# A change to a kernel

A Trainium2 kernel in Tile. Each change is traced through the code before it is run; then its result is given, and at the end why.

## The inputs

From the reference program:

~~~python
D_MODEL = 2048
BATCH = 1
SEQ = 512
DEPTH = 1
MIX_WIDTH = D_MODEL
HG_DK = 128
HG_DV = 128
HG_HEADS = (MIX_WIDTH // 2) // HG_DV
HG_K = HG_HEADS * HG_DK
HG_V = HG_HEADS * HG_DV
GDN_DK = 128
GDN_DV = 128
GDN_HEADS = (MIX_WIDTH - HG_V) // GDN_DV
GDN_K = GDN_HEADS * GDN_DK
GDN_V = GDN_HEADS * GDN_DV
CONV_W = 4
CHUNK = 64
D_FF = 4 * D_MODEL
N_DIR = 2
EPS = 1e-6
IN_SPLITS = (HG_K, HG_K, HG_K, HG_V, HG_V,
             GDN_K, GDN_K, GDN_V, GDN_V,
             N_DIR * GDN_HEADS, N_DIR * GDN_HEADS)
IN_COLS = sum(IN_SPLITS)
kernel_name = "hymba_style_hgrn2_gated_deltanet_encoder_layer"
_first_inputs = setup_inputs
_narrow_inputs = setup_inputs
~~~

The reference program's inputs, by name, type and shape:

~~~text
x: float32 [1, 512, 2048]
norm1_w: float32 [1, 2048]
w_in: float32 [1, 2048, 9248]
hg_lb_logits_fwd: float32 [2, 1024]
hg_lb_logits_bwd: float32 [2, 1024]
hg_norm_w: float32 [1, 128]
gdn_conv_w: float32 [1, 4, 3072]
gdn_a_log: float32 [1, 2, 8]
gdn_dt_bias: float32 [1, 2, 8]
gdn_norm_w: float32 [1, 128]
w_out: float32 [1, 2048, 2048]
norm2_w: float32 [1, 2048]
w_mlp_in: float32 [1, 2048, 8192]
w_mlp_out: float32 [1, 8192, 2048]
final_norm_w: float32 [2048]
~~~

## The kernel

This version passes the check below. Parts that the changes do not touch are left out, as marked.

~~~python
from contextlib import ExitStack
import concourse.bass as bass
from concourse import mybir
from concourse._compat import with_exitstack
from concourse.masks import make_identity
F32 = mybir.dt.float32
F32R = mybir.dt.float32r
I32 = mybir.dt.int32
AF = mybir.ActivationFunctionType
ALU = mybir.AluOpType
AX = mybir.AxisListType
PSUM = bass.MemoryType.PSUM
DRAM = bass.MemoryType.DRAM
P = 128
T = 512
NT = T // P
D = 2048
KT = D // P
FF = 4 * D
HD = 128
NH = 8
EPS = 1e-6
BIG = 1e30
DK_SCALE = HD ** -0.5
HQ, HFF, HFB, HI, HG, GQ, GK, GV, GZ, GB = (i * 1024 for i in range(10))
@with_exitstack
def encoder_layer_kernel(ctx, tc, x, norm1_w, w_in, lb_fwd, lb_bwd, hg_norm_w, conv_w,
# ... lines 28 to 30 left out
    act, dve, pool, pe, sp = nc.scalar, nc.vector, nc.gpsimd, nc.tensor, nc.sync
    x = x[0]
    w_in, w_out, w_mlp_in, w_mlp_out = w_in[0], w_out[0], w_mlp_in[0], w_mlp_out[0]
    out = out[0]
    def show(name, ap):
        if dbg and name in dbg:
            sp.dma_start(dbg[name], ap)
    const = ctx.enter_context(tc.tile_pool(name="const", bufs=1))
    big = ctx.enter_context(tc.tile_pool(name="big", bufs=1))
    wp = ctx.enter_context(tc.tile_pool(name="wp", bufs=1))
    small = ctx.enter_context(tc.tile_pool(name="small", bufs=2))
    psp = ctx.enter_context(tc.tile_pool(name="psp", bufs=2, space=PSUM))
    psm = ctx.enter_context(tc.tile_pool(name="psm", bufs=6, space=PSUM))
    dram = ctx.enter_context(tc.tile_pool(name="dram", bufs=1, space=DRAM))
    RAW_BUFS, HL_BUFS = 3, 3
    SUB_RATE = 1000.0
    def bank(name):
        return psm.tile([P, 512], F32, tag="mx", name=name)
    def pbank(name):
        return psp.tile([P, 512], F32, tag="pj", name=name)
    def split(raw, name):
        wh = wp.tile([P, 1024], F32R, tag="wh", name="wh_" + name, bufs=HL_BUFS)
        wl = wp.tile([P, 1024], F32R, tag="wl", name="wl_" + name, bufs=HL_BUFS)
        act.activation(wh, raw, AF.Copy)
        dve.tensor_tensor(wl, raw, wh.bitcast(F32), ALU.subtract)
        return wh, wl
    def load_cols(w, k0, c0, name):
        with tc.high_priority():
            raw = wp.tile([P, 1024], F32, tag="raw", name="raw_" + name, bufs=RAW_BUFS)
            sp.dma_start(raw.rearrange("p (k c) -> p k c", c=P),
                         w[k0 * P:(k0 + 8) * P, c0:c0 + P].rearrange("(k p) c -> p k c", p=P))
            wh, wl = split(raw, name)
        return wh.rearrange("p (k c) -> p k c", c=P), wl.rearrange("p (k c) -> p k c", c=P)
    def load_rows(w, k0, c0, name):
        with tc.high_priority():
            raw = wp.tile([P, 1024], F32, tag="raw", name="raw_" + name, bufs=RAW_BUFS)
            sp.dma_start(raw.rearrange("p (k c) -> p k c", c=512),
                         w[k0 * P:(k0 + 2) * P, c0:c0 + 512].rearrange("(k p) c -> p k c", p=P))
            wh, wl = split(raw, name)
        return wh.rearrange("p (k c) -> p k c", c=512), wl.rearrange("p (k c) -> p k c", c=512)
    def mm3(ps, ah, al, bh, bl, start, stop):
        pe.matmul(ps, ah, bh, start=start, stop=False)
        pe.matmul(ps, ah, bl, start=False, stop=False)
        return pe.matmul(ps, al, bh, start=False, stop=stop)
    def project(w, c0, rh, rl, name, width=P):
        ps = pbank("pj_" + name)
        for half in range(2):
            if width == P:
                wh, wl = load_cols(w, half * 8, c0, f"{name}_{half}")
            else:
                with tc.high_priority():
                    raw = wp.tile([P, 1024], F32, tag="raw", name=f"raw_{name}_{half}", bufs=RAW_BUFS)
                    rv = raw.rearrange("p (k c) -> p k c", c=P)
                    pool.memset(rv, 0.0)
                    sp.dma_start(rv[:, :, 0:width],
                                 w[half * 1024:(half + 1) * 1024, c0:c0 + width].rearrange("(k p) c -> p k c", p=P))
                    wh, wl = split(raw, f"{name}_{half}")
                wh = wh.rearrange("p (k c) -> p k c", c=P)
                wl = wl.rearrange("p (k c) -> p k c", c=P)
            for quarter in range(2):
                for j in range(quarter * 4, quarter * 4 + 4):
                    k = half * 8 + j
                    mm3(ps, wh[:, j], wl[:, j], rh[:, k], rl[:, k], k == 0, k == KT - 1)
                yield ps
    ident = const.tile([P, P], F32, name="ident")
    make_identity(nc, ident)
    eps_c = const.tile([P, 1], F32, name="eps_c")
    dve.memset(eps_c, EPS)
    mhalf = const.tile([P, 1], F32, name="mhalf")
    dve.memset(mhalf, -0.5)
    phalf = const.tile([P, 1], F32, name="phalf")
    dve.memset(phalf, 0.5)
    vec = const.tile([P, 66], F32, name="vec")
    N1, N2, LBF, LBB, HGN, GDN = 0, 16, 32, 48, 64, 65
    ph1 = ExitStack()
    c1 = ph1.enter_context(tc.tile_pool(name="c1", bufs=1))
    wk = ph1.enter_context(tc.tile_pool(name="wk", bufs=1))
    WK_BUFS = 20
    def work(name):
        return wk.tile([P, 512], F32, tag="w", name=name, bufs=WK_BUFS)
    def v4(ap):
        return ap.rearrange("p (n t) -> p n t", t=P)
    convc = c1.tile([P, 96], F32, name="convc")
    lbc = c1.tile([P, 4, 8], F32, name="lbc")
    def small_vectors():
        rows = work("vrows")
        sp.dma_start(rows[0:16, 0:P], norm1_w[0].rearrange("(k p) -> k p", p=P))
        sp.dma_start(rows[16:32, 0:P], norm2_w[0].rearrange("(k p) -> k p", p=P))
        sp.dma_start(rows[32:48, 0:P], lb_fwd.rearrange("r (k p) -> (r k) p", p=P))
        sp.dma_start(rows[48:64, 0:P], lb_bwd.rearrange("r (k p) -> (r k) p", p=P))
        sp.dma_start(rows[64:65, 0:P], hg_norm_w)
        sp.dma_start(rows[65:66, 0:P], gdn_norm_w)
        sp.dma_start(rows[0:96, P:2 * P], conv_w[0].rearrange("w (k p) -> (w k) p", p=P))
        pv = bank("pvec")
        pe.transpose(out=pv[:, 0:66], in_=rows[0:66, 0:P], identity=ident[0:66, 0:66])
        pe.transpose(out=pv[:, 128:224], in_=rows[0:96, P:2 * P], identity=ident[0:96, 0:96])
        dve.tensor_copy(vec, pv[:, 0:66])
        dve.tensor_copy(convc, pv[:, 128:224])
    def lower_bounds():
        mx = small.tile([P, 8], F32, name="lbmx")
        e0 = small.tile([P, 8], F32, name="lbe0")
        e1 = small.tile([P, 8], F32, name="lbe1")
        for d, base in ((0, LBF), (1, LBB)):
            l0, l1 = vec[:, base:base + 8], vec[:, base + 8:base + 16]
            dve.tensor_tensor(mx, l0, l1, ALU.max)
            dve.tensor_tensor(e0, l0, mx, ALU.subtract)
            dve.tensor_tensor(e1, l1, mx, ALU.subtract)
            act.activation(e0, e0, AF.Exp)
            act.activation(e1, e1, AF.Exp)
            dve.tensor_tensor(e1, e0, e1, ALU.add)
            dve.reciprocal(e1, e1)
            dve.tensor_tensor(lbc[:, 2 * d], e0, e1, ALU.mult)
            dve.tensor_scalar(lbc[:, 2 * d + 1], lbc[:, 2 * d], -1.0, 1.0, ALU.mult, ALU.add)
    hh = big.tile([P, KT, T], F32R, tag="A0", name="hh")
    hl = big.tile([P, KT, T], F32R, tag="A1", name="hl")
    def rms_scale(ss, n, width, name, post=None):
        r = small.tile([P, n], F32, name="rs_" + name, tag=f"rs{n}", bufs=4)
        dve.tensor_scalar(r, ss, 1.0 / width, EPS, ALU.mult, ALU.add)
        pool.tensor_tensor(r, r, mhalf.to_broadcast([P, n]), ALU.pow)
        return r
    def first_norm():
        xs = []
        xb = [big.tile([P, 2, D], F32, tag=tg, name="x_" + tg) for tg in ("B00", "B10")]
        for t in range(NT):
            xt = xb[t // 2][:, t % 2]
            sp.dma_start(xt, x[t * P:(t + 1) * P, :])
            xs.append(xt)
        for t in range(NT):
            ss = small.tile([P, 4], F32, name=f"ss1_{t}", tag="ss1")
            for q in range(4):
                junk = work(f"sq_{t}_{q}")
                act.activation(junk, xs[t][:, q * 512:(q + 1) * 512], AF.Square, accum_out=ss[:, q:q + 1])
            s1 = small.tile([P, 1], F32, name=f"s1_{t}", tag="s1")
            dve.tensor_reduce(s1, ss, AX.X, ALU.add)
            r = rms_scale(s1, 1, D, f"n1_{t}")
            dve.tensor_scalar(xs[t], xs[t], r, None, ALU.mult)
        for k in range(KT):
            ps = bank(f"tr1_{k}")
            for t in range(NT):
                pe.transpose(out=ps[:, t * P:(t + 1) * P], in_=xs[t][:, k * P:(k + 1) * P], identity=ident)
            act.activation(hh[:, k], ps, AF.Copy, scale=vec[:, N1 + k:N1 + k + 1])
            dve.scalar_tensor_tensor(hl[:, k], ps, vec[:, N1 + k:N1 + k + 1], hh[:, k].bitcast(F32),
                                     ALU.mult, ALU.subtract)
    ctx.enter_context(tc.manual_schedule(engines={mybir.EngineType.PE}))
    small_vectors()
    first_norm()
    lower_bounds()
    show("hh", hh.bitcast(F32).rearrange("p k t -> p (k t)"))
    tris = v4(work("tris"))
    up, lo, zero = tris[:, 0], tris[:, 1], tris[:, 2]
    upi = c1.tile([P, P], I32, name="upi")
    loi = c1.tile([P, P], I32, name="loi")
    neg_up = c1.tile([P, P], F32, name="neg_up")
    neg_lo = c1.tile([P, P], F32, name="neg_lo")
    pos_lo = c1.tile([P, P], F32, name="pos_lo")
    rst = c1.tile([P, T], F32, name="rst")
    def tri(dst, src, fill, lower, strict=False):
        s = -1 if lower else 1
        pool.affine_select(dst, src, pattern=[[s, P]], compare_op=ALU.is_gt if strict else ALU.is_ge,
                           fill=fill, base=0, channel_multiplier=-s)
    one = c1.tile([P, P], F32, name="one")
    def masks():
        pool.memset(one, 1.0)
        pool.memset(zero, 0.0)
        tri(up, one, 0.0, False)
        tri(lo, one, 0.0, True)
        dve.tensor_copy(upi, up)
        dve.tensor_copy(loi, lo)
        tri(neg_up, zero, -BIG, False)
        tri(neg_lo, zero, -BIG, True)
        tri(pos_lo, zero, BIG, True)
        pool.memset(rst, 1.0)
        pool.memset(rst[:, 0:T:32], 0.0)
    masks()
    CF64, CF128, WBF, SFX, CB64, CB128, WAB, PFX, TOTF, TOTB = range(10)
    beta = c1.tile([P, NT, 16], F32, name="beta")
    cum = c1.tile([P, 10, NT, 8], F32, name="cum")
    gdec = c1.tile([P, 6, NT, 8], F32, name="gdec")
    EGF, EGB, KSF, KSB, DLF, DLB = range(6)
    gc_rows = dram.tile([16, T], F32, name="gc_rows")
    def decays():
        yield "ba"
        pba = banks_of.pop("ba")
        ba = work("ba")
        act.activation(ba[0:32, :], pba[0:32, :], AF.Copy)
        yield 1
        pn = bank("pban")
        for n in range(NT):
            pe.transpose(out=pn[:, n * 32:(n + 1) * 32], in_=ba[0:32, n * P:(n + 1) * P],
                         identity=ident[0:32, 0:32])
        nat = pn[:, 0:128].rearrange("p (n c) -> p n c", c=32)
        act.activation(beta, nat[:, :, 0:16], AF.Sigmoid)
        dtb = small.tile([P, 16], F32, name="dtb")
        nal = small.tile([P, 16], F32, name="nal")
        sp.dma_start(dtb, dt_bias.rearrange("o d h -> o (d h)").to_broadcast([P, 16]))
        sp.dma_start(nal, a_log.rearrange("o d h -> o (d h)").to_broadcast([P, 16]))
        ebase = small.tile([P, 1], F32, name="ebase")
# ... lines 228 to 230 left out
        t5 = tw[:, 0:5 * 64].rearrange("p (i n c) -> p i n c", i=5, c=16)
        xa, e, s, s2, acc = (t5[:, i] for i in range(5))
        b16 = dtb.unsqueeze(1).to_broadcast([P, NT, 16])
        dve.tensor_tensor(xa, nat[:, :, 16:32], b16, ALU.add)
        dve.tensor_scalar(e, xa, -1.0, None, ALU.mult)
        dve.tensor_tensor(e, e, xa, ALU.min)
        act.activation(e, e, AF.Exp)
        dve.tensor_scalar(s, e, 2.0, None, ALU.add)
        dve.reciprocal(s, s)
        dve.tensor_tensor(s, e, s, ALU.mult)
        dve.tensor_tensor(s2, s, s, ALU.mult)
        dve.tensor_scalar(acc, s2, 1.0 / 17, 1.0 / 15, ALU.mult, ALU.add)
        for c in (13, 11, 9, 7, 5, 3, 1):
            dve.tensor_tensor(acc, acc, s2, ALU.mult)
            dve.tensor_scalar(acc, acc, 1.0 / c, None, ALU.add)
        dve.tensor_tensor(acc, acc, s, ALU.mult)
        dve.tensor_scalar(xa, xa, 0.0, None, ALU.max)
        dve.scalar_tensor_tensor(acc, acc, 2.0, xa, ALU.mult, ALU.add)
        dve.tensor_scalar(nal, nal, -1.0, None, ALU.mult)
        g = c1.tile([P, NT, 16], F32, name="g")
        dve.tensor_tensor(g, acc, nal.unsqueeze(1).to_broadcast([P, NT, 16]), ALU.mult)
        show("beta", beta.rearrange("p n c -> p (n c)"))
        show("g", g.rearrange("p n c -> p (n c)"))
        yield 2
        cw = [work("cm0"), work("cm1")]
        cm = [v4(cw[0])[:, i] for i in range(4)] + [v4(cw[1])[:, i] for i in range(4)]
        upb, lob, wbf, wab, ups, los = cm[:6]
        pool.tensor_copy(upb, up)
        pool.memset(upb[0:64, 64:128], 0.0)
        pool.tensor_copy(lob, lo)
        pool.memset(lob[64:128, 0:64], 0.0)
        tri(los, one, 0.0, True, strict=True)
        tri(ups, one, 0.0, False, strict=True)
# ... lines 264 to 266 left out
        pool.tensor_scalar(wab[64:128, 64:128], ups[64:128, 64:128], -1.0, None, ALU.mult)
        pc = bank("pcum")
        for i, (m, d) in enumerate(((upb, 0), (up, 0), (wbf, 0), (los, 0), (lob, 1), (lo, 1), (wab, 1),
                                    (ups, 1), (one, 0), (one, 1))):
            pe.matmul(pc[:, i * 32:(i + 1) * 32], m, g[:, :, d * 8:(d + 1) * 8], start=True, stop=True)
# ... lines 272 to 274 left out
        for d, m in ((0, upb), (1, lob)):
            pr = bank(f"prow{d}")
            for n in range(NT):
                pe.matmul(pr[0:8, n * P:(n + 1) * P], g[:, n, d * 8:(d + 1) * 8], m, start=True, stop=True)
            rw = work(f"rowsb{d}")
            act.activation(rw[0:8, :], pr[0:8, :], AF.Copy)
            sp.dma_start(gc_rows[d * 8:(d + 1) * 8, :], rw[0:8, :])
        show("cum", cum.rearrange("p i n h -> p (i n h)"))
        yield 0
    def conv_silu(ps, ch, name):
        y = work("cv_" + name)
        w = [convc[:, 24 * j + ch:24 * j + ch + 1] for j in range(4)]
        act.activation(y, ps, AF.Copy, scale=w[2])
        dve.scalar_tensor_tensor(y[:, 2:T], ps[:, 0:T - 2], w[0], y[:, 2:T], ALU.mult, ALU.add)
        dve.scalar_tensor_tensor(y[:, 1:T], ps[:, 0:T - 1], w[1], y[:, 1:T], ALU.mult, ALU.add)
        dve.scalar_tensor_tensor(y[:, 0:T - 1], ps[:, 1:T], w[3], y[:, 0:T - 1], ALU.mult, ALU.add)
        act.activation(y, y, AF.Silu)
        return y
    k_sp = dram.tile([NH, P, T], F32, name="k_sp")
    m_sp = dram.tile([P, 64, 64], F32, name="m_sp")
    c_sp = dram.tile([2, NH, NT, 64, 64], F32, name="c_sp")
    x_sp = dram.tile([P, 64, 64], F32, name="x_sp")
    xt_sp = dram.tile([P, 64, 64], F32, name="xt_sp")
    ccol = c1.tile([P, 2, NT, 8], F32, name="ccol")
    ssk = c1.tile([P, NT, 8], F32, name="ssk")
    def bcast_rows(d, h, name):
        gb = work(name)
        sp.dma_start(gb, gc_rows[d * 8 + h:d * 8 + h + 1, :].to_broadcast([P, T]))
        return gb
    def decay_matrix(gb, wa, wb, mask, sign, h):
        for n in range(NT):
            for half, w in ((0, wa), (1, wb)):
                c = n * P + half * 64
                dve.scalar_tensor_tensor(gb[:, c:c + 64], gb[:, c:c + 64], cum[:, w, n, h:h + 1],
                                         mask[:, half * 64:half * 64 + 64], ALU.subtract, ALU.add)
        act.activation(gb, gb, AF.Exp, scale=sign)
    def delta_first(h):
        yield f"gk{h}"
        k = conv_silu(banks_of.pop(f"gk{h}"), NH + h, f"k{h}")
        sp.dma_start(k_sp[h], k)
        gbs = [bcast_rows(d, h, f"gb1_{d}_{h}") for d in range(2)]
        decay_matrix(gbs[0], CF128, CF64, pos_lo, -1.0, h)
        decay_matrix(gbs[1], WAB, CB64, neg_lo, 1.0, h)
        yield 2
        G = bank(f"G{h}")
        for n in range(NT):
            c = slice(n * P, (n + 1) * P)
            pe.matmul(G[:, c], k[:, c], k[:, c], start=True, stop=True)
        junk = work(f"junk{h}")
        for n in range(NT):
            c = slice(n * P, (n + 1) * P)
            dve.scalar_tensor_tensor(junk[:, c], G[:, c], 1.0, ident, ALU.mult, ALU.mult,
                                     accum_out=ssk[:, n, h:h + 1])
        rk2 = small.tile([P, NT], F32, name=f"rk2_{h}", tag="rk2")
        dve.tensor_scalar(rk2, ssk[:, :, h], EPS, None, ALU.add)
        dve.reciprocal(rk2, rk2)
        nck = small.tile([P, 2, NT], F32, name=f"nck_{h}", tag="nck")
        for d in range(2):
            dve.tensor_tensor(ccol[:, d, :, h], beta[:, :, d * 8 + h], rk2, ALU.mult)
            dve.tensor_scalar(nck[:, d], ccol[:, d, :, h], -1.0, None, ALU.mult)
        for d in range(2):
            gb = gbs[d]
            for n in range(NT):
                c = slice(n * P, (n + 1) * P)
                dve.scalar_tensor_tensor(gb[:, c], G[:, c], nck[:, d, n:n + 1], gb[:, c], ALU.mult, ALU.mult)
            p0 = d * 64 + h * 8
            g4 = v4(gb)
            for a in range(2):
                r = slice(a * 64, a * 64 + 64)
                sp.dma_start(m_sp[p0 + a:p0 + 8:2].rearrange("n r c -> r n c"), g4[r, :, r])
            sp.dma_start(c_sp[d, h].rearrange("n r c -> r n c"), g4[64:128, :, 0:64])
        yield 0
    def substitution():
        Y = big.tile([P, 64, 64], F32, tag="B10", name="Y")
        prod = wk.tile([P, 1024], F32, name="prod")
        with tc.high_priority():
            sp.dma_start(Y[0:64], m_sp[0:64])
            sp.dma_start(Y[64:128], m_sp[64:128])
# ... lines 353 to 361 left out
        for q in range(8):
            xt = work(f"xt{q}")
            xv = xt.rearrange("p (c r) -> p c r", r=64)
            act.activation(xv, Y[:, :, q * 8:(q + 1) * 8].rearrange("p r c -> p c r"), AF.Copy)
            sp.dma_start(xt_sp[:, q * 8:(q + 1) * 8, :], xv)
        yield 0
    mixh = big.tile([P, NH, T], F32, tag="B00", name="mixh")
    def head_norm(o, qcol, wcol, dst, name):
        o4 = v4(o)
        ss = small.tile([P, NT], F32, name="oss_" + name, tag="oss")
        on = work("on_" + name)
        for n in range(NT):
            act.activation(v4(on)[:, n], o4[:, n], AF.Square, accum_out=ss[:, n:n + 1])
        r = small.tile([P, NT], F32, name="orr_" + name, tag="orr")
        if qcol is None:
            dve.tensor_scalar(r, ss, DK_SCALE * DK_SCALE / HD, EPS, ALU.mult, ALU.add)
            pool.tensor_tensor(r, r, mhalf.to_broadcast([P, NT]), ALU.pow)
            dve.tensor_scalar(r, r, DK_SCALE, None, ALU.mult)
        else:
            dve.tensor_tensor(r, qcol, qcol, ALU.mult)
            dve.tensor_tensor(r, r, ss, ALU.mult)
            dve.tensor_scalar(r, r, 1.0 / HD, EPS, ALU.mult, ALU.add)
            pool.tensor_tensor(r, r, mhalf.to_broadcast([P, NT]), ALU.pow)
            dve.tensor_tensor(r, r, qcol, ALU.mult)
        dve.tensor_tensor(v4(on), o4, r.unsqueeze(2).to_broadcast([P, NT, P]), ALU.mult)
        yield 3
        act.activation(dst, transpose4(on, "on_" + name), AF.Copy, scale=wcol)
    def transpose4(src, name):
        pt = bank("tr_" + name)
        for n in range(NT):
            pe.transpose(out=pt[:, n * P:(n + 1) * P], in_=src[:, n * P:(n + 1) * P], identity=ident)
        return pt
    amf = c1.tile([P, NT, P], F32, name="amf")
    amb = c1.tile([P, NT, P], F32, name="amb")
    pool.memset(amf, 0.0)
    pool.memset(amb, 0.0)
    def b32(ap):
        return ap.rearrange("p (b j) -> p b j", j=32)
    def pairs(ap, j):
        return ap.rearrange("p (m two j) -> p m two j", two=2, j=j)
    class Direction:
        pass
    def hgrn_gates(h, d, pf, q):
        lbv, oml = lbc[:, 2 * d, h:h + 1], lbc[:, 2 * d + 1, h:h + 1]
        s1, s2 = work(f"s1_{d}_{h}"), work(f"s2_{d}_{h}")
        act.activation(s1, pf, AF.Sigmoid)
        act.activation(s2, pf, AF.Sigmoid, scale=-1.0)
        act.activation(s1, s1, AF.Ln, scale=oml, bias=lbv)
        c, cr, cl = work(f"c_{d}_{h}"), work(f"cr_{d}_{h}"), work(f"cl_{d}_{h}")
        if d == 0:
            dve.tensor_tensor_scan(c, rst, s1, 0.0, ALU.mult, ALU.add)
        else:
            dve.tensor_tensor_scan(c[:, ::-1], rst, s1[:, ::-1], 0.0, ALU.mult, ALU.add)
        ref = 15 if d == 0 else 16
        last = 31 if d == 0 else 0
        c32 = b32(c)
        dve.tensor_tensor(b32(cr), c32, c32[:, :, ref:ref + 1].to_broadcast([P, 16, 32]), ALU.subtract)
        dve.tensor_tensor(b32(cl), c32, c32[:, :, last:last + 1].to_broadcast([P, 16, 32]), ALU.subtract)
        r = Direction()
        r.d = d
        r.first, r.second = (0, 1) if d == 0 else (1, 0)
        r.dl32 = small.tile([P, 16], F32, name=f"dl32_{d}_{h}", tag="dl32", bufs=4)
        act.activation(s1, cr, AF.Exp)
        act.activation(cr, cr, AF.Exp, scale=-1.0)
        act.activation(cl, cl, AF.Exp, scale=-1.0)
# ... lines 427 to 432 left out
        r.qp, r.kp, r.qi, r.ks = s1, cr, c, cl
        return r
    def hgrn_extend(h, r, size, dl, name):
        n = T // (2 * size)
        dl2 = dl.rearrange("p (m two) -> p m two", two=2)
        qv, kv = pairs(r.qi, size), pairs(r.ks, size)
        dve.tensor_tensor(qv[:, :, r.second], qv[:, :, r.second],
                          dl2[:, :, r.first:r.first + 1].to_broadcast([P, n, size]), ALU.mult)
        dve.tensor_tensor(kv[:, :, r.first], kv[:, :, r.first],
                          dl2[:, :, r.second:r.second + 1].to_broadcast([P, n, size]), ALU.mult)
        out_dl = small.tile([P, n], F32, name=f"{name}_{r.d}_{h}", tag=name, bufs=4)
        dve.tensor_tensor(out_dl, dl2[:, :, 0], dl2[:, :, 1], ALU.mult)
        return out_dl
    def hgrn_scores_32(h, r):
        r.A = bank(f"A_{r.d}_{h}")
        for n in range(NT):
            b = n * P
            pe.matmul(r.A[:, b:b + P], r.kp[:, b:b + P], r.qp[:, b:b + P], start=True, stop=True)
            for a in range(2):
                s0, t0 = 64 * a + 32 * r.first, 64 * a + 32 * r.second
                pe.matmul(r.A[s0:s0 + 32, b + t0:b + t0 + 32], r.ks[:, b + s0:b + s0 + 32],
                          r.qi[:, b + t0:b + t0 + 32], start=True, stop=True)
        r.dl64 = hgrn_extend(h, r, 32, r.dl32, "dl64")
    def hgrn_scores_64(h, r):
        s0, t0 = 64 * r.first, 64 * r.second
        for n in range(NT):
            b = n * P
            pe.matmul(r.A[s0:s0 + 64, b + t0:b + t0 + 64], r.ks[:, b + s0:b + s0 + 64],
                      r.qi[:, b + t0:b + t0 + 64], start=True, stop=True)
        dve.copy_predicated((amf, amb)[r.d], (upi, loi)[r.d].unsqueeze(1).to_broadcast([P, NT, P]), v4(r.A))
        r.dl128 = hgrn_extend(h, r, 64, r.dl64, "dl128")
    def hgrn_states(h, r, v):
        KV = bank(f"KV_{r.d}_{h}")
# ... lines 466 to 478 left out
    def hgrn_keys(h, r):
        kps = transpose4(r.ks, f"ks_{r.d}_{h}")
        r.kn = work(f"kn_{r.d}_{h}")
        act.activation(r.kn, kps, AF.Copy)
# ... lines 483 to 509 left out
        at = work(f"at{h}")
# ... lines 511 to 528 left out
    def delta_second(h):
        k = work(f"kr{h}")
        sp.dma_start(k, k_sp[h])
        tf = wk.tile([P, NT, P], F32, name=f"tf{h}", tag="tf", bufs=2)
        tb = wk.tile([P, NT, P], F32, name=f"tb{h}", tag="tb", bufs=2)
        pool.memset(tf[64:128, :, 0:64], 0.0)
        pool.memset(tb[0:64, :, 64:128], 0.0)
        ex = wk.tile([P, NT, 64], F32, name=f"ex{h}", tag="ex", bufs=1)
        cc = wk.tile([P, 2, NT, 64], F32, name=f"cc{h}", tag="cc", bufs=1)
# ... lines 538 to 565 left out
        cols = small.tile([P, 6, NT], F32, name=f"cols{h}", tag="cols")
# ... lines 567 to 583 left out
        vT = conv_silu(banks_of.pop(f"gv{h}"), 2 * NH + h, f"v{h}")
        Pt = bank(f"Pt{h}")
        for n in range(NT):
            c = slice(n * P, (n + 1) * P)
# ... lines 588 to 590 left out
        q2 = work(f"q2{h}")
        act.activation(q2, q, AF.Square)
        yield 2
        pss = bank(f"pss{h}")
        for n in range(NT):
            pe.matmul(pss[:, n:n + 1], q2[:, n * P:(n + 1) * P], one[:, 0:1], start=True, stop=True)
# ... lines 597 to 603 left out
        yield 1
        o = bank(f"go{h}")
        stb = [bank(f"st{d}_{h}") for d in range(2)]
        oi = [work(f"oi{d}_{h}") for d in range(2)]
        S = [None, None]
        for i in range(NT):
            R, V, cs = [None, None], [None, None], [None, None]
            for d in range(2):
                n = i if d == 0 else NT - 1 - i
                c = cs[d] = slice(n * P, (n + 1) * P)
                st, rv = stb[d], (rvf, rvb)[d]
# ... lines 615 to 619 left out
                R[d] = wk.tile([P, P], F32, name=f"R{d}_{i}_{h}", tag="R", bufs=3)
                dve.scalar_tensor_tensor(R[d], st[:, 0:128], (cef, ceb)[d][:, n:n + 1], rv[:, c],
                                         ALU.mult, ALU.add)
                act.activation(oi[d][:, c], st[:, 128:256], AF.Copy,
                               scale=gdec[:, (EGF, EGB)[d], n, h:h + 1])
            if i > 0:
                yield 1
            for d in range(2):
                n = i if d == 0 else NT - 1 - i
                pe.matmul(stb[d][:, 256:384], (tf, tb)[d][:, n], R[d], start=True, stop=True)
                V[d] = wk.tile([P, P], F32, name=f"V{d}_{i}_{h}", tag="V", bufs=3)
                act.activation(V[d], stb[d][:, 256:384], AF.Copy, scale=1.0 if d == 0 else cb[:, n:n + 1])
            yield 1
            if i < NT - 1:
                for d in range(2):
                    n = i if d == 0 else NT - 1 - i
                    st = stb[d]
                    pe.matmul(st[:, 384:512], (ksf, ksb)[d][:, cs[d]], V[d], start=True, stop=True)
                    Sn = wk.tile([P, P], F32, name=f"S{d}_{i}_{h}", tag="S", bufs=5)
                    if i == 0:
                        dve.tensor_copy(Sn, st[:, 384:512])
                    else:
                        dve.scalar_tensor_tensor(Sn, S[d], gdec[:, (DLF, DLB)[d], n, h:h + 1], st[:, 384:512],
                                                 ALU.mult, ALU.add)
                    S[d] = Sn
            for d in range(2):
                pe.matmul(o[:, cs[d]], (df, db)[d][:, cs[d]], V[d], start=(i == 0 and d == 0), stop=True,
                          skip_group_check=True)
            if i < NT - 1:
                yield 1
        osb = work(f"osb{h}")
        dve.tensor_tensor(osb[:, 128:512], o[:, 128:512], oi[0][:, 128:512], ALU.add)
        act.activation(osb[:, 0:128], o[:, 0:128], AF.Copy)
        dve.tensor_tensor(osb[:, 0:384], osb[:, 0:384], oi[1][:, 0:384], ALU.add)
        yield from head_norm(osb, rq, vec[:, GDN:GDN + 1], mix["g"][:, h], f"gd{h}")
        yield 0
    def gate(name, dst):
        yield name
        pz = banks_of.pop(name)
        s = work("gt_" + name)
        act.activation(s, pz, AF.Silu)
        yield ("head", name)
        dve.tensor_tensor(dst(), dst(), s, ALU.mult)
        yield 0
    banks_of, done, mix = {}, set(), {}
    running = []
    class Job:
        def __init__(self, gen, name):
            self.gen, self.name, self.wait, self.need = gen, name, 0, None
        def step(self):
            if self.need is not None:
                if self.need not in done:
                    return True
                self.need = None
            elif self.wait > 0:
                self.wait -= 1
                if self.wait > 0:
                    return True
            y = next(self.gen, None)
            if y is None or y == 0:
                done.add(("end", self.name))
                return False
            if isinstance(y, int):
                self.wait = y
            else:
                self.need = y if isinstance(y, str) else ("end", GATED[y[1]])
                if self.need in done:
                    return self.step()
            return True
    def advance():
        for job in list(running):
            if not job.step():
                running.remove(job)
    def start(gen, name):
        job = Job(gen, name)
        running.append(job)
        if not job.step():
            running.remove(job)
    def column_tile(name, c0, width=P):
        for i, ps in enumerate(project(w_in, c0, hh, hl, name, width)):
            if i == 3:
                banks_of[name] = ps
                done.add(name)
            if steps_after is not None:
                steps_after()
            advance()
    GATED = {}
    for h in range(NH):
        GATED[f"gg{h}"] = f"hgrn{h}"
        GATED[f"gz{h}"] = f"delta{h}"
    steps_after = None
    start(decays(), "decays")
    column_tile("ba", GB, 32)
    for h in range(NH):
        start(delta_first(h), f"first{h}")
        column_tile(f"gk{h}", GK + h * P)
    sub = substitution()
    budget = [0.0]
    def substitute():
        budget[0] += SUB_RATE
        while budget[0] > 0:
            c = next(sub, None)
            if c is None:
                return
            budget[0] -= c
    for h in range(NH):
        start(hgrn_head(h), f"hgrn{h}")
        for nm, c0 in (("hq", HQ), ("hff", HFF), ("hfb", HFB), ("hi", HI)):
            column_tile(f"{nm}{h}", c0 + h * P)
            if h == 0 and nm == "hq":
                steps_after = substitute
    for _ in sub:
        pass
    steps_after = None
    mix["g"] = big.tile([P, NH, T], F32, tag="B10", name="mixg")
    gates = [(f"gg{h}", HG + h * P, lambda h=h: mixh[:, h]) for h in range(NH)]
    gates += [(f"gz{h}", GZ + h * P, lambda h=h: mix["g"][:, h]) for h in range(NH)]
    LATE = 5
    def one_gate():
        nm, c0, dst = gates.pop(0)
        start(gate(nm, dst), nm)
        column_tile(nm, c0)
    early = len(gates) - LATE
    for h in range(NH):
        start(delta_second(h), f"delta{h}")
        column_tile(f"gq{h}", GQ + h * P)
        column_tile(f"gv{h}", GV + h * P)
        while early > 0 and len(gates) - LATE > early * (NH - 1 - h) // NH:
            one_gate()
    while gates:
        one_gate()
    while running:
        advance()
    show("oh", mixh.rearrange("p k t -> p (k t)"))
    show("og", mix["g"].rearrange("p k t -> p (k t)"))
    mh = big.tile([P, KT, T], F32R, tag="A0", name="mh")
    ml = big.tile([P, KT, T], F32R, tag="A1", name="ml")
    for k in range(KT):
        src = mixh[:, k] if k < NH else mix["g"][:, k - NH]
        act.activation(mh[:, k], src, AF.Copy)
        dve.tensor_tensor(ml[:, k], src, mh[:, k].bitcast(F32), ALU.subtract)
    ph1.close()
    ph2 = ctx.enter_context(tc.tile_pool(name="ph2", bufs=1))
    h2h = ph2.tile([P, KT, T], F32R, name="h2h")
    h2l = ph2.tile([P, KT, T], F32R, name="h2l")
    x2 = [big.tile([P, 2, D], F32, tag=tg, name="x2_" + tg) for tg in ("B00", "B10")]
    def x2v(t, g):
        return x2[t // 2][:, t % 2, g * 512:(g + 1) * 512]
    ss2 = const.tile([P, NT, 4], F32, name="ss2")
    ss3 = const.tile([P, NT, 4], F32, name="ss3")
    r2 = const.tile([P, NT], F32, name="r2")
    def h2_tiles(g):
        for j in range(4):
            k = g * 4 + j
            pt = bank(f"tr2_{k}")
            for t in range(NT):
                pe.transpose(out=pt[:, t * P:(t + 1) * P], in_=x2v(t, g)[:, j * P:(j + 1) * P], identity=ident)
            act.activation(h2h[:, k], pt, AF.Copy, scale=vec[:, N2 + k:N2 + k + 1])
            dve.scalar_tensor_tensor(h2l[:, k], pt, vec[:, N2 + k:N2 + k + 1], h2h[:, k].bitcast(F32),
                                     ALU.mult, ALU.subtract)
    for g in range(4):
        banks = [bank(f"wo_{g}_{t}") for t in range(NT)]
        for kk in range(KT // 2):
            wh, wl = load_rows(w_out, kk * 2, g * 512, f"wo{g}_{kk}")
            for j in range(2):
                k = kk * 2 + j
                for t in range(NT):
                    mm3(banks[t], mh[:, k, t * P:(t + 1) * P], ml[:, k, t * P:(t + 1) * P], wh[:, j], wl[:, j],
                        k == 0, k == KT - 1)
            if g > 0 and kk == 1:
                h2_tiles(g - 1)
        for t in range(NT):
            xr = ph2.tile([P, 512], F32, tag="xr", name=f"xr_{g}_{t}", bufs=2)
            sp.dma_start(xr, x[t * P:(t + 1) * P, g * 512:(g + 1) * 512])
            dve.tensor_tensor(x2v(t, g), xr, banks[t], ALU.add)
            jk = ph2.tile([P, 512], F32, tag="xr", name=f"jk_{g}_{t}", bufs=2)
            act.activation(jk, x2v(t, g), AF.Square, accum_out=ss2[:, t, g:g + 1])
    for t in range(NT):
        show(f"x2_{t}", x2[t // 2][:, t % 2])
    dve.tensor_reduce(r2, ss2, AX.X, ALU.add)
    dve.tensor_scalar(r2, r2, 1.0 / D, EPS, ALU.mult, ALU.add)
    dve.reciprocal(r2, r2)
    FB = 8
    NB = FF // (FB * P)
    def hidden(hid, f, pa, name):
        rl = ph2.tile([P, T], F32, tag="rl", name="rl" + name, bufs=2)
        act.activation(rl, pa, AF.Relu)
        dve.tensor_tensor(rl, rl, rl, ALU.mult)
        act.activation(hid[:, 0, f], rl, AF.Copy)
        dve.tensor_tensor(hid[:, 1, f], rl, hid[:, 0, f].bitcast(F32), ALU.subtract)
    def finish(fb, g, t, ps):
        dve.scalar_tensor_tensor(x2v(t, g), ps, r2[:, t:t + 1], x2v(t, g), ALU.mult, ALU.add)
        if fb == NB - 1:
            jk = ph2.tile([P, 512], F32, tag="xr", name=f"jk3_{g}_{t}", bufs=2)
            act.activation(jk, x2v(t, g), AF.Square, accum_out=ss3[:, t, g:g + 1])
    def last_norm(t):
        s3 = small.tile([P, 1], F32, name=f"s3_{t}", tag="s3")
        dve.tensor_reduce(s3, ss3[:, t], AX.X, ALU.add)
        r = rms_scale(s3, 1, D, f"n3_{t}")
        for i in range(2):
            xv = x2[t // 2][:, t % 2, i * 1024:(i + 1) * 1024]
            dve.scalar_tensor_tensor(xv, xv, r, fw[i], ALU.mult, ALU.mult)
            sp.dma_start(out[t * P:(t + 1) * P, i * 1024:(i + 1) * 1024], xv)
    def hid_mm(ps, hid, f, t, wh, wl):
        c = slice(t * P, (t + 1) * P)
        mm3(ps, hid[:, 0, f, c], hid[:, 1, f, c], wh, wl, f == 0, f == FB - 1)
    for fb in range(NB):
        hid = big.tile([P, 2, FB, T], F32R, tag=f"A{fb % 2}", name=f"hid{fb}")
        tiles = [project(w_mlp_in, (fb * FB + f) * P, h2h, h2l, f"mi{fb}_{f}") for f in range(FB)]
        if fb == 0:
            for _ in range(3):
                next(tiles[0])
            h2_tiles(3)
            for _ in range(2):
                next(tiles[1])
        for f in range(FB):
            for pa in tiles[f]:
                pass
            hidden(hid, f, pa, f"{fb}_{f}")
        for g in range(4):
            if fb == NB - 1 and g == 3:
                break
            banks = [bank(f"mo{fb}_{g}_{t}") for t in range(NT)]
            for kk in range(FB // 2):
                wh, wl = load_rows(w_mlp_out, fb * FB + kk * 2, g * 512, f"mo{fb}_{g}_{kk}")
                for j in range(2):
                    for t in range(NT):
                        hid_mm(banks[t], hid, kk * 2 + j, t, wh[:, j], wl[:, j])
            for t in range(NT):
                finish(fb, g, t, banks[t])
    wlast = big.tile([P, 2, FB, 512], F32R, tag=f"A{NB % 2}", name="wlast")
    for kk in range(FB // 2):
        k0 = (NB - 1) * FB + kk * 2
        raw = wp.tile([P, 1024], F32, tag="raw", name=f"raw_last{kk}", bufs=RAW_BUFS)
        sp.dma_start(raw.rearrange("p (k c) -> p k c", c=512),
                     w_mlp_out[k0 * P:(k0 + 2) * P, 1536:2048].rearrange("(k p) c -> p k c", p=P))
        dst = wlast[:, :, kk * 2:kk * 2 + 2].rearrange("p s k c -> p s (k c)")
        act.activation(dst[:, 0], raw, AF.Copy)
        dve.tensor_tensor(dst[:, 1], raw, dst[:, 0].bitcast(F32), ALU.subtract)
    fw = [wp.tile([P, 1024], F32, tag="raw", name=f"fw{i}", bufs=RAW_BUFS) for i in range(2)]
    for i in range(2):
        sp.dma_start(fw[i], final_norm_w[i * 1024:(i + 1) * 1024].unsqueeze(0).to_broadcast([P, 1024]))
    for t in range(NT):
        ps = bank(f"last{t}")
        for f in range(FB):
            hid_mm(ps, hid, f, t, wlast[:, 0, f], wlast[:, 1, f])
        finish(NB - 1, 3, t, ps)
        last_norm(t)
_INS = ['x', 'norm1_w', 'w_in', 'hg_lb_logits_fwd', 'hg_lb_logits_bwd', 'hg_norm_w', 'gdn_conv_w',
        'gdn_a_log', 'gdn_dt_bias', 'gdn_norm_w', 'w_out', 'norm2_w', 'w_mlp_in', 'w_mlp_out', 'final_norm_w']
_OUTS = [((1, 512, 2048), 'float32')]
def kernel(**inputs):
# ... lines 872 to 878 left out
    for name in _INS:
        a = _np.ascontiguousarray(inputs[name])
        arrays[f"in_{name}_dram"] = a
        args.append(nc.dram_tensor(f"in_{name}_dram", a.shape, _mybir.dt.from_np(a.dtype), kind="ExternalInput").ap())
    for i, (shape, dtype) in enumerate(_OUTS):
        dt = _mybir.dt.from_np(_np.dtype(dtype))
        args.append(nc.dram_tensor(f"out_{i}_dram", shape, dt, kind="ExternalOutput").ap())
    with _tile.TileContext(nc) as tc:
        encoder_layer_kernel(tc, *args)
    r = _run(nc, [arrays], core_ids=[0])
    got = tuple(r.results[0][f"out_{i}_dram"] for i in range(len(_OUTS)))
    return got[0]
~~~

## The check

Each version is built for the chip and then run in the instruction-level simulator with its race detector on. The run must end, and the outputs must be finite and agree with the reference within bounds. A version can fail by a data race, a semaphore race, a deadlock, NaN or inf, wrong values, a read of memory that it has not written, or a refusal by the build. The simulator fills memory that was never written with NaN and refuses most reads of bytes that still belong to an earlier tile. Tile gives a tile its slot at its first write; tiles of one tag take their slots in the order in which the code first writes them, while other ready work may be reordered; a deadlock over slots is found when the kernel is built.

## Change 1, to the kernel above

~~~diff
--- before.py
+++ after.py
@@ -43,7 +43,7 @@
     psm = ctx.enter_context(tc.tile_pool(name="psm", bufs=6, space=PSUM))
     dram = ctx.enter_context(tc.tile_pool(name="dram", bufs=1, space=DRAM))
     RAW_BUFS, HL_BUFS = 3, 3
-    SUB_RATE = 1000.0
+    SUB_RATE = 800.0
     def bank(name):
         return psm.tile([P, 512], F32, tag="mx", name=name)
     def pbank(name):
@@ -72,7 +72,7 @@
         pe.matmul(ps, ah, bh, start=start, stop=False)
         pe.matmul(ps, ah, bl, start=False, stop=False)
         return pe.matmul(ps, al, bh, start=False, stop=stop)
-    def project(w, c0, rh, rl, name, width=P):
+    def project(w, c0, rh, rl, name, width=P, between=None):
         ps = pbank("pj_" + name)
         for half in range(2):
             if width == P:
@@ -90,8 +90,16 @@
             for quarter in range(2):
                 for j in range(quarter * 4, quarter * 4 + 4):
                     k = half * 8 + j
+                    if between is not None:
+                        between(k)
                     mm3(ps, wh[:, j], wl[:, j], rh[:, k], rl[:, k], k == 0, k == KT - 1)
                 yield ps
+    x_in = [big.tile([P, 2, D], F32, tag=tg, name="x_" + tg) for tg in ("B00", "B10")]
+    xs = [x_in[t // 2][:, t % 2] for t in range(NT)]
+    with tc.high_priority():
+        for t in range(NT):
+            for i in range(2):
+                sp.dma_start(xs[t][:, i * 1024:(i + 1) * 1024], x[t * P:(t + 1) * P, i * 1024:(i + 1) * 1024])
     ident = const.tile([P, P], F32, name="ident")
     make_identity(nc, ident)
     eps_c = const.tile([P, 1], F32, name="eps_c")
@@ -148,34 +156,33 @@
         dve.tensor_scalar(r, ss, 1.0 / width, EPS, ALU.mult, ALU.add)
         pool.tensor_tensor(r, r, mhalf.to_broadcast([P, n]), ALU.pow)
         return r
-    def first_norm():
-        xs = []
-        xb = [big.tile([P, 2, D], F32, tag=tg, name="x_" + tg) for tg in ("B00", "B10")]
-        for t in range(NT):
-            xt = xb[t // 2][:, t % 2]
-            sp.dma_start(xt, x[t * P:(t + 1) * P, :])
-            xs.append(xt)
+    def row_norms():
         for t in range(NT):
             ss = small.tile([P, 4], F32, name=f"ss1_{t}", tag="ss1")
             for q in range(4):
                 junk = work(f"sq_{t}_{q}")
-                act.activation(junk, xs[t][:, q * 512:(q + 1) * 512], AF.Square, accum_out=ss[:, q:q + 1])
+                xq = xs[t][:, q * 512:(q + 1) * 512]
+                if q % 2 == 0:
+                    act.activation(junk, xq, AF.Square, accum_out=ss[:, q:q + 1])
+                else:
+                    dve.scalar_tensor_tensor(junk, xq, 1.0, xq, ALU.mult, ALU.mult, accum_out=ss[:, q:q + 1])
             s1 = small.tile([P, 1], F32, name=f"s1_{t}", tag="s1")
             dve.tensor_reduce(s1, ss, AX.X, ALU.add)
             r = rms_scale(s1, 1, D, f"n1_{t}")
             dve.tensor_scalar(xs[t], xs[t], r, None, ALU.mult)
-        for k in range(KT):
-            ps = bank(f"tr1_{k}")
-            for t in range(NT):
+    def h_transposes(ks):
+        bs = [bank(f"tr1_{k}") for k in ks]
+        for t in range(NT):
+            for k, ps in zip(ks, bs):
                 pe.transpose(out=ps[:, t * P:(t + 1) * P], in_=xs[t][:, k * P:(k + 1) * P], identity=ident)
+        for k, ps in zip(ks, bs):
             act.activation(hh[:, k], ps, AF.Copy, scale=vec[:, N1 + k:N1 + k + 1])
             dve.scalar_tensor_tensor(hl[:, k], ps, vec[:, N1 + k:N1 + k + 1], hh[:, k].bitcast(F32),
                                      ALU.mult, ALU.subtract)
     ctx.enter_context(tc.manual_schedule(engines={mybir.EngineType.PE}))
-    small_vectors()
-    first_norm()
-    lower_bounds()
-    show("hh", hh.bitcast(F32).rearrange("p k t -> p (k t)"))
+    with tc.high_priority():
+        small_vectors()
+        row_norms()
     tris = v4(work("tris"))
     up, lo, zero = tris[:, 0], tris[:, 1], tris[:, 2]
     upi = c1.tile([P, P], I32, name="upi")
@@ -239,11 +246,10 @@
         dve.reciprocal(s, s)
         dve.tensor_tensor(s, e, s, ALU.mult)
         dve.tensor_tensor(s2, s, s, ALU.mult)
-        dve.tensor_scalar(acc, s2, 1.0 / 17, 1.0 / 15, ALU.mult, ALU.add)
-        for c in (13, 11, 9, 7, 5, 3, 1):
-            dve.tensor_tensor(acc, acc, s2, ALU.mult)
-            dve.tensor_scalar(acc, acc, 1.0 / c, None, ALU.add)
-        dve.tensor_tensor(acc, acc, s, ALU.mult)
+        dve.tensor_scalar(acc, s2, 1.0 / 17, None, ALU.mult)
+        for c in (15, 13, 11, 9, 7, 5, 3):
+            dve.scalar_tensor_tensor(acc, acc, 1.0 / c, s2, ALU.add, ALU.mult)
+        dve.scalar_tensor_tensor(acc, acc, 1.0, s, ALU.add, ALU.mult)
         dve.tensor_scalar(xa, xa, 0.0, None, ALU.max)
         dve.scalar_tensor_tensor(acc, acc, 2.0, xa, ALU.mult, ALU.add)
         dve.tensor_scalar(nal, nal, -1.0, None, ALU.mult)
@@ -251,7 +257,7 @@
         dve.tensor_tensor(g, acc, nal.unsqueeze(1).to_broadcast([P, NT, 16]), ALU.mult)
         show("beta", beta.rearrange("p n c -> p (n c)"))
         show("g", g.rearrange("p n c -> p (n c)"))
-        yield 2
+        yield 4
         cw = [work("cm0"), work("cm1")]
         cm = [v4(cw[0])[:, i] for i in range(4)] + [v4(cw[1])[:, i] for i in range(4)]
         upb, lob, wbf, wab, ups, los = cm[:6]
@@ -312,6 +318,7 @@
         yield f"gk{h}"
         k = conv_silu(banks_of.pop(f"gk{h}"), NH + h, f"k{h}")
         sp.dma_start(k_sp[h], k)
+        yield ("decays",)
         gbs = [bcast_rows(d, h, f"gb1_{d}_{h}") for d in range(2)]
         decay_matrix(gbs[0], CF128, CF64, pos_lo, -1.0, h)
         decay_matrix(gbs[1], WAB, CB64, neg_lo, 1.0, h)
@@ -682,7 +689,7 @@
             if isinstance(y, int):
                 self.wait = y
             else:
-                self.need = y if isinstance(y, str) else ("end", GATED[y[1]])
+                self.need = y if isinstance(y, str) else ("end", GATED[y[1]] if len(y) == 2 else y[0])
                 if self.need in done:
                     return self.step()
             return True
@@ -695,8 +702,8 @@
         running.append(job)
         if not job.step():
             running.remove(job)
-    def column_tile(name, c0, width=P):
-        for i, ps in enumerate(project(w_in, c0, hh, hl, name, width)):
+    def column_tile(name, c0, width=P, between=None):
+        for i, ps in enumerate(project(w_in, c0, hh, hl, name, width, between)):
             if i == 3:
                 banks_of[name] = ps
                 done.add(name)
@@ -709,7 +716,11 @@
         GATED[f"gz{h}"] = f"delta{h}"
     steps_after = None
     start(decays(), "decays")
-    column_tile("ba", GB, 32)
+    with tc.high_priority():
+        h_transposes(range(0, 6))
+    column_tile("ba", GB, 32, lambda k: h_transposes([k + 5]) if 0 < k < 11 else None)
+    lower_bounds()
+    show("hh", hh.bitcast(F32).rearrange("p k t -> p (k t)"))
     for h in range(NH):
         start(delta_first(h), f"first{h}")
         column_tile(f"gk{h}", GK + h * P)
@@ -768,15 +779,18 @@
     ss2 = const.tile([P, NT, 4], F32, name="ss2")
     ss3 = const.tile([P, NT, 4], F32, name="ss3")
     r2 = const.tile([P, NT], F32, name="r2")
-    def h2_tiles(g):
-        for j in range(4):
-            k = g * 4 + j
-            pt = bank(f"tr2_{k}")
-            for t in range(NT):
-                pe.transpose(out=pt[:, t * P:(t + 1) * P], in_=x2v(t, g)[:, j * P:(j + 1) * P], identity=ident)
-            act.activation(h2h[:, k], pt, AF.Copy, scale=vec[:, N2 + k:N2 + k + 1])
-            dve.scalar_tensor_tensor(h2l[:, k], pt, vec[:, N2 + k:N2 + k + 1], h2h[:, k].bitcast(F32),
-                                     ALU.mult, ALU.subtract)
+    def h2_tile(k):
+        g, j = k // 4, k % 4
+        pt = pbank(f"tr2_{k}")
+        for t in range(NT):
+            pe.transpose(out=pt[:, t * P:(t + 1) * P], in_=x2v(t, g)[:, j * P:(j + 1) * P], identity=ident)
+        act.activation(h2h[:, k], pt, AF.Copy, scale=vec[:, N2 + k:N2 + k + 1])
+        dve.scalar_tensor_tensor(h2l[:, k], pt, vec[:, N2 + k:N2 + k + 1], h2h[:, k].bitcast(F32),
+                                 ALU.mult, ALU.subtract)
+    for t in range(NT):
+        for i in range(2):
+            sp.dma_start(x2[t // 2][:, t % 2, i * 1024:(i + 1) * 1024],
+                         x[t * P:(t + 1) * P, i * 1024:(i + 1) * 1024])
     for g in range(4):
         banks = [bank(f"wo_{g}_{t}") for t in range(NT)]
         for kk in range(KT // 2):
@@ -786,12 +800,10 @@
                 for t in range(NT):
                     mm3(banks[t], mh[:, k, t * P:(t + 1) * P], ml[:, k, t * P:(t + 1) * P], wh[:, j], wl[:, j],
                         k == 0, k == KT - 1)
-            if g > 0 and kk == 1:
-                h2_tiles(g - 1)
+            if g > 0 and kk % 2 == 1:
+                h2_tile((g - 1) * 4 + kk // 2)
         for t in range(NT):
-            xr = ph2.tile([P, 512], F32, tag="xr", name=f"xr_{g}_{t}", bufs=2)
-            sp.dma_start(xr, x[t * P:(t + 1) * P, g * 512:(g + 1) * 512])
-            dve.tensor_tensor(x2v(t, g), xr, banks[t], ALU.add)
+            dve.tensor_tensor(x2v(t, g), x2v(t, g), banks[t], ALU.add)
             jk = ph2.tile([P, 512], F32, tag="xr", name=f"jk_{g}_{t}", bufs=2)
             act.activation(jk, x2v(t, g), AF.Square, accum_out=ss2[:, t, g:g + 1])
     for t in range(NT):
@@ -829,9 +841,11 @@
         if fb == 0:
             for _ in range(3):
                 next(tiles[0])
-            h2_tiles(3)
-            for _ in range(2):
-                next(tiles[1])
+            h2_tile(12)
+            next(tiles[1])
+            for k in (13, 14, 15):
+                h2_tile(k)
+            next(tiles[1])
         for f in range(FB):
             for pa in tiles[f]:
                 pass
~~~

### Trace

Step 1, the hunks in order.
- `SUB_RATE` goes from 1000 to 800, so fewer substitution steps are issued per quarter.
- `project` gains `between`, called with k before each `mm3`.
- `x_in` is taken from tags B00 and B10 of `big`; x arrives in eight half-row DMAs.
- `first_norm` is split into `row_norms` (squares alternate between act and dve) and `h_transposes(ks)` (tag "mx"). `lower_bounds` moves later.
- The series in `decays` is rewritten and `yield 2` becomes `yield 4`.
- `delta_first` gains `yield ("decays",)`; `Job.step` handles a one-element tuple.
- `column_tile` passes `between`. The first six transposes precede the "ba" tile and ten more run inside it.
- `h2_tiles(g)` becomes `h2_tile(k)`, whose bank is `pbank` (tag "pj") instead of `bank` (tag "mx"). x is loaded into `x2` by DMA, so the residual add is in place.
- In w_out, `h2_tile` runs at odd kk. At fb == 0, tiles 12 to 15 are interleaved with `next(tiles[1])`.

Step 2, substitution rate. Does a slower rate leave work unissued? `for _ in sub: pass` drains the generator before `mix["g"]` is taken on B10. The generator's inner lines are left out, so its slot pressure cannot be counted.

Step 3, `h_transposes` and six "mx" banks. `small_vectors` takes one bank (pvec). `range(0, 6)` then takes six, so the sixth reuses pvec's slot. pvec is freed by two dve copies that depend only on PE transposes issued earlier, so nothing later on PE is awaited. All six are evacuated by act and dve after t = 3. Inside "ba", k=1 makes tile 6, k=5 makes tile 10, k=10 makes tile 15, each in a fresh bank freed by evacuation. The matmul at k reads `hh[:, k]`: k=0 has tiles 0 to 5, k=6 was made at k=1, k=15 at k=10. Every read has a writer before it. The accumulating "ba" bank belongs to "pj" and the transposes go to other banks, so no start flag clears its bits.

Step 4, `row_norms`. Is the dve form with `accum_out` legal? Both inputs are the same SBUF view and the output is SBUF fp32; the two writers of `ss` touch different columns of one tile, and the `tensor_reduce` after them depends on both. `xs` is written by DMA earlier under the same name. `mhalf` is set before `rms_scale`. This closes.

Step 5, `lower_bounds` after "ba". It reads `vec`, written in `small_vectors`, and writes `lbc`, read in `hgrn_gates`. Heads start only after the gk loop, so the write is issued first.

Step 6, the series. The old form ends as s·(1 + s2/3 + … + s2^8/17). In the new one, acc = s2/17; c=15 gives (s2/17 + 1/15)·s2; c=3 gives (… + 1/3)·s2; then (acc + 1)·s. It is the same polynomial, and the argument order matches the earlier `scalar_tensor_tensor` uses.

Step 7, job order. "ba" done at i=3: `decays` runs to `yield 1`. gk0 i=0: it runs on to `yield 4`. i=1, 2, 3 leave wait at 3, 2, 1. At gk0 i=3 `first0` convolves and yields `("decays",)`. Does the need name match? The conditional binds inside the tuple: `("end", y[0])` = ("end", "decays"), which `done.add(("end", self.name))` supplies. At gk1 i=0 `decays` issues cum and gc_rows and ends; `first0` comes later in the same `advance` and issues its `bcast_rows`. Without that yield, `first0` would have been issued ahead of the writes of `gc_rows`; with it, the order is right. `first1` finds the need already in `done` and steps straight on.

Step 8, x2 by DMA. B00 and B10 hold `mixh` and `mixg` until the `mh`/`ml` copies have read them; the first x2 DMA takes the slot after those releases. The copies need no later SP DMA. `dve.tensor_tensor(x2v, x2v, banks[t], ALU.add)` has one PSUM input, within the VectorE limit the Trainium skill gives on its PSUM page.

Step 9, `h2_tile` in w_out. At g=1, kk=1, 3, 5, 7 give k=0, 1, 2, 3; g=2 gives 4 to 7; g=3 gives 8 to 11. Column block g-1 of x2 was finished at the end of the previous g. "pj" has two slots and no `project` is open here, so each tile takes one and frees it on evacuation.

Step 10, fb == 0. "pj" comes from `psp`, `bufs=2`. How many "pj" tiles are live at each call?
- `for _ in range(3): next(tiles[0])`: `pj_mi0_0` is first written and takes slot A. Quarters k = 0 to 11 are issued. The fourth quarter, k = 12 to 15, is not, so A stays live until that quarter and then `hidden(hid, 0, …)`.
- `h2_tile(12)`: `tr2_12` takes slot B, with four transposes, an act read and a dve read. B is freed.
- `next(tiles[1])`: the generator starts, `ps = pbank(...)`; its first matmul writes `pj_mi0_1` into B. Quarter k = 0 to 3 is issued. B stays live until three more quarters and `hidden(hid, 1, …)`.
- `h2_tile(13)`: `pbank("tr2_13")` needs a third slot at its first transpose. A and B are both open.

Step 11, can either slot be freed before that transpose? A's release needs the last quarter of `tiles[0]`, issued in `for pa in tiles[f]` at f = 0, after `h2_tile(13)`, `(14)`, `(15)` and a `next(tiles[1])`. Those matmuls also read `h2h[:, 13]`, which only the eviction of `tr2_13` writes, so A needs `tr2_13` by data as well. B's release needs `tiles[1]` through k = 15, which reads `h2h[:, 13]` too. Reordering cannot help: PE is under `tc.manual_schedule(engines={mybir.EngineType.PE})`, so it keeps code order, and the data dependence would close the cycle even without that. So `tr2_13` waits for A or B, and both wait for `tr2_13`.

Step 12, could the old structure have hidden this? Before, `h2_tiles(3)` used `bank` (tag "mx", six slots) with `tiles[0]` the only open "pj" tile, then opened `tiles[1]` as the second. Now the transposes share "pj", and `next(tiles[1])` stands between tile 12 and tile 13. `h2_tile(12)` alone would fit, and the second open accumulation is what exhausts the two slots.

Step 13, weighing. Steps 3 to 9 give no fault. The slot cycle of steps 10 and 11 involves no timing: it arises on every schedule and is visible when slots are allotted, so the build should report it before simulation. Nothing printed suggests a refusal on space or operands before that. The forecast is a deadlock over the "pj" slots at `tr2_13`.

Verdict before the run: it deadlocks (chance of passing: 3 in 100).

### Result

The version deadlocked.

~~~text
DeadlockException: Deadlock detected!
Tile wh_mi0_2_0_10019 (needed by I-10021, InstActivation from kernel.py::54) is waiting for a slot of tag 'wh' of pool 'wp' (bufs=3); all of that tag's slots are held by wh_mi0_0_1_9889, wh_mi0_1_0_9915, wh_mi0_1_1_9983.
Tile raw_mi0_3_1_10113 (needed by I-10114, InstDMACopy from kernel.py::60) is waiting for a slot of tag 'raw' of pool 'wp' (bufs=3); all of that tag's slots are held by raw_mi0_2_0_10017, raw_mi0_2_1_10047, raw_mi0_3_0_10083.
Tile tr2_13_9931 (needed by I-9932, InstMatmult from kernel.py::786) is waiting for a slot of tag 'pj' of pool 'psp' (bufs=2); all of that tag's slots are held by pj_mi0_0_9856, pj_mi0_1_9912.
If the tiles on a line above must be live at the same time, raise bufs= for their tag or give some of them another tag.
  line 900, in kernel: with _tile.TileContext(nc) as tc:
~~~

## Trying a fix

Steps 10 and 11 found it: `tr2_13_9931`, needed by I-9932, waits for tag 'pj' of `psp`, whose two slots `pj_mi0_0_9856` and `pj_mi0_1_9912` hold until matmuls that read `h2h[:, 13]`. Tiles 13 to 15 need another tag; "mx" has no open accumulation there.

~~~diff
--- before.py
+++ after.py
@@ -780,7 +780,7 @@
     ss3 = const.tile([P, NT, 4], F32, name="ss3")
     r2 = const.tile([P, NT], F32, name="r2")
-    def h2_tile(k):
+    def h2_tile(k, get=pbank):
         g, j = k // 4, k % 4
-        pt = pbank(f"tr2_{k}")
+        pt = get(f"tr2_{k}")
         for t in range(NT):
             pe.transpose(out=pt[:, t * P:(t + 1) * P], in_=x2v(t, g)[:, j * P:(j + 1) * P], identity=ident)
@@ -845,5 +845,5 @@
             next(tiles[1])
             for k in (13, 14, 15):
-                h2_tile(k)
+                h2_tile(k, bank)
             next(tiles[1])
         for f in range(FB):
~~~

Tiles 13 to 15 now take "mx" slots, freed by the residual adds of g = 3, which are issued before them and need no later matmul. The two open projections keep both "pj" slots and then find every `h2h` column written. PSUM stays at eight banks. The `wh` and `raw` waits come from the same stall and should go with it. A fault in the simulated run, hidden until now, is the main risk. Chance of passing: 88 in 100.

The patched version passed the check.

The run confirms that the build no longer deadlocks and that the outputs hold in the simulator; the patched version was not run on a chip. The patch cures the fault for the check. It gives up only the "pj" bank for tiles 13 to 15 and keeps the interleaving with `next(tiles[1])`. The try names only the residual adds of g = 3, but the four banks of g = 3 hold four of the six "mx" slots, and the adds of g = 2 free the other two. Both sets of adds are issued before tile 13, so the conclusion stands. No other printed place needs mending: `h2_tile(12)` and the calls in w_out meet at most one open "pj" accumulation.

## Why change 1 failed

The deciding rule, from the code and the message, is that an open accumulation keeps its slot until `hidden` reads it, so a temporary tile whose result that accumulation needs must find a slot that no such accumulation holds. Here the two open projections held both "pj" slots. In the kernel before the change, `h2_tiles` used `bank`, with six "mx" slots, which kept the transposes out of "pj".

On a chip. The build stops while the instructions are being ordered, so no program exists and nothing reaches a chip.

The trace in hindsight. The forecast of a deadlock at `tr2_13` was right, and steps 10 and 11 decided it. The trace did not follow the blockage into the `wh` and `raw` tags, where matmuls queued behind the blocked transposes kept the weight tiles live. Step 2 leaves the inner lines of `substitution` uncounted; the patched version's pass shows that the new `SUB_RATE` does no harm under this check. The same pass supports the conclusions of steps 3 to 9, since the repair changes only the bank of tiles 13 to 15, which those steps do not use, but it tests none of those hunks alone. The trace named no second fault, and none showed.

To carry over. When a change moves a temporary PSUM tile to the tag of long accumulations, or interleaves it with them, count the accumulators open at each call against `bufs`. If they hold every slot, check whether each of them needs that temporary's result in order to finish, or has matmuls that come after the temporary's on an engine that keeps code order. Either one closes the cycle.
